# A change to a kernel

A Trainium2 kernel in raw Bass. Each change is traced through the code before it is run; then its result is given, and at the end why.

## The inputs

From the reference program:

~~~python
D_MODEL = 2048
BATCH = 1
SEQ = 512
DEPTH = 2
DEC_BATCH = 8
DEC_SEQ = 4
PAST_LEN = 4096
PAGE_SIZE = 128
PLE_DIM = 256
CONV_W = 4
EPS = 1e-6
N_EVEN = (DEPTH + 1) // 2
N_ODD = DEPTH // 2
DN_HEADS = 8
DN_DK = 128
DN_DV = 128
DN_W = DN_HEADS * DN_DV
DN_QKV = 2 * DN_HEADS * DN_DK + DN_W
DN_CHUNK = 64
GLA_HEADS = 4
GLA_DK = 128
GLA_DV = 256
GLA_KW = GLA_HEADS * GLA_DK
GLA_W = GLA_HEADS * GLA_DV
GLA_RANK = 16
GLA_GATE_NORM = 16.0
GLA_CHUNK = 16
AB_SIZES = (DN_QKV, DN_HEADS, DN_HEADS, DN_W, GLA_KW, GLA_KW, GLA_W, GLA_RANK, GLA_W)
AB_IN = sum(AB_SIZES)
AB_OUT = DN_W + GLA_W
SSD_HEADS = 16
SSD_HEADDIM = 64
SSD_W = SSD_HEADS * SSD_HEADDIM
SSD_GROUPS = 4
SSD_STATE = 64
SSD_XBC = SSD_W + 2 * SSD_GROUPS * SSD_STATE
SSD_CHUNK = 64
LRU_W = 1024
LRU_BLOCKS = 16
LRU_BS = LRU_W // LRU_BLOCKS
LRU_C = 8.0
CD_SIZES = (SSD_W, SSD_XBC, SSD_HEADS, LRU_W, LRU_W)
CD_IN = sum(CD_SIZES)
CD_OUT = SSD_W + LRU_W
kernel_name = 'hybrid_deltanet_gla_ssd_rglru_step'
~~~

The reference program's inputs, by name, type and shape:

~~~text
x_prompt: float32 [1, 512, 2048]
x_sample: float32 [8, 4, 2048]
state_dn: float32 [1, 8, 8, 128, 128]
state_dn_conv: float32 [1, 8, 3, 3072]
state_gla: float32 [1, 8, 4, 128, 256]
state_ssd: float32 [1, 8, 16, 64, 64]
state_ssd_conv: float32 [1, 8, 3, 1536]
state_lru: float32 [1, 8, 1024]
state_lru_conv: float32 [1, 8, 3, 1024]
p_prompt: float32 [2, 1, 512, 256]
p_sample: float32 [2, 8, 4, 256]
norm_g: float32 [2, 2048]
final_norm: float32 [2048]
ab_w_in: float32 [1, 2048, 7200]
dn_conv_w: float32 [1, 4, 3072]
dn_a_log: float32 [1, 8]
dn_dt_bias: float32 [1, 8]
dn_norm: float32 [1, 128]
gla_wa2: float32 [1, 16, 512]
gla_ba: float32 [1, 512]
gla_norm: float32 [1, 256]
ab_w_out: float32 [1, 2048, 2048]
cd_w_in: float32 [1, 2048, 4624]
ssd_conv_w: float32 [1, 4, 1536]
ssd_conv_b: float32 [1, 1536]
ssd_a_log: float32 [1, 16]
ssd_dt_bias: float32 [1, 16]
ssd_d: float32 [1, 16]
ssd_norm: float32 [1, 1024]
lru_conv_w: float32 [1, 4, 1024]
lru_conv_b: float32 [1, 1024]
lru_wa: float32 [1, 16, 64, 64]
lru_ba: float32 [1, 1024]
lru_wx: float32 [1, 16, 64, 64]
lru_bx: float32 [1, 1024]
lru_lambda: float32 [1, 1024]
cd_w_out: float32 [1, 2048, 2048]
ple_w_proj: float32 [2, 256, 2048]
ple_norm: float32 [2, 2048]
ple_w_gate: float32 [2, 2048, 2048]
~~~

## The kernel

This version passes the check below. Parts that the changes do not touch are left out, as marked.

~~~python
from contextlib import ExitStack
import concourse.bass as bass
from concourse import mybir
F32, F32R, BF16, U16 = mybir.dt.float32, mybir.dt.float32r, mybir.dt.bfloat16, mybir.dt.uint16
ALU = mybir.AluOpType
ACT = mybir.ActivationFunctionType
P = 128
D_MODEL, SEQ, NB, LS = 2048, 512, 8, 4
NS = NB * LS
T = SEQ + NS
NT = SEQ // P
KT = D_MODEL // P
# ... lines 13 to 20 left out
HALF = T // 2
D0 = SEQ - HALF
# ... lines 23 to 33 left out
    tiles = [("ab", 0, (AB_BETA, AB_A, AB_LR, AB_LR), "ab")]
    for h in range(DN_H):
        tiles += [("ab", 0, (c + P * h,), "ab") for c in (0, DN_W, 2 * DN_W, AB_Z)]
    for h in range(GLA_H):
        tiles += [("ab", 0, (c,), "ab") for c in (AB_GQ + P * h, AB_GK + P * h, AB_GV + 2 * P * h,
                                                   AB_GV + 2 * P * h + P, AB_GZ + 2 * P * h, AB_GZ + 2 * P * h + P)]
    tiles += [("abo", 0, (P * c,), "out0") for c in range(KT)]
    tiles += [("gate", 0, (P * c,), "gate0") for c in range(KT)]
    tiles += [("cd", 0, (CD_DT,), "cd")]
    tiles += [("cd", 0, (CD_XBC + SSD_W + P * c,), "cd") for c in range(4)]
    for p in range(SSD_H // 2):
        tiles += [("cd", 0, (c + P * p,), "cd") for c in (CD_XBC, 0)]
    for j in range(LRU_W // P):
        tiles += [("cd", 0, (c + P * j,), "cd") for c in (CD_XL, CD_ZL)]
    tiles += [("cdo", 0, (P * c,), "out1") for c in range(KT)]
    tiles += [("gate", 1, (P * c,), "gate1") for c in range(KT)]
# ... lines 50 to 64 left out
            ("o1", "gl_o1", 2), ("sb0", "gl_snew", 1), ("sb1", "gl_snew", 2), ("n", "gl_ln", 1)]
# ... lines 66 to 71 stand in the diff
UNITS = [("ab_rows", 0)] + [("dn", h) for h in range(DN_H)] + [("gla", h) for h in range(GLA_H)] + [("ab_tail", 0)]
UNITS_CD = [("cd_rows", 0), ("bc", 0)] + [("ssd", p) for p in range(SSD_H // 2)] + \
           [("lru", j) for j in range(LRU_W // P)] + [("cd_tail", 0)]
def group_table():
    order, count = [], {}
    def add(unit, name, reader, value):
# ... lines 78 to 101 left out
    for layer in range(2):
# ... lines 103 to 122 left out
        once(("norm", 1 + 2 * layer), "n", "nrm_ln")
        for i in range(2):
            once(("gate", layer), f"p{i}", "in_copied")
        for c in range(KT):
            once(("gate", layer), f"g{c}", "gate_read")
        once(("norm", 2 + 2 * layer), "n", "nrm_ln")
    for t in range(NT + 1):
        for i in range(2):
# ... lines 131 to 137 stand in the diff
dn_nwk dn_mwk dn_u dn_um dn_s dn_gs dn_snew dn_osq dn_o1 dn_rstd dn_y
# ... lines 139 to 143 left out
tail_copied tail_made nrm_y sp_sel ssd_stored y_stored0 y_stored1 p_loaded wp_loaded0 wp_loaded1 gate_sig gate_read gate_done out_copied zeroed consts_set masks_loaded""".split()
# ... lines 145 to 157 left out
def trunk(nc, I, O):
    with ExitStack() as ctx:
        def sb(name, shape, dt=F32):
            return ctx.enter_context(nc.sbuf_tensor(name, shape, dt))
        S = {n: ctx.enter_context(nc.semaphore("s_" + n)) for n in SEMS}
        psd = [ctx.enter_context(nc.psum_tensor(f"psd{i}", [P, 1024], F32)) for i in range(2)]
        psw = [ctx.enter_context(nc.psum_tensor(f"psw{i}", [P, 1024], F32)) for i in range(2)]
        xh, xl = sb("xh", [P, KT, T], F32R), sb("xl", [P, KT, T], F32R)
        arena = sb("arena", [P, KT * T])
        KH = KT // 2
        NW = 3
        w_raw = sb("w_raw", [P, NW, KH, P])
        w_hi, w_lo = sb("w_hi", [P, NW, KH, P], F32R), sb("w_lo", [P, NW, KH, P], F32R)
        raws = sb("raws", [P, 6 * T])
        stage = sb("stage", [P, 2, T])
        extra = sb("extra", [P, 4 * T])
        sbuf = sb("states", [P, 2048])
# ... lines 175 to 179 left out
        ident, ones = sb("ident", [P, P]), sb("ones", [P, P])
# ... lines 181 to 202 left out
        def hT(c):
            return arena[:, T * c:T * (c + 1)]
# ... lines 205 to 210 left out
        TILES = column_tiles()
# ... lines 212 to 214 left out
        first = {}
        for d, t in enumerate(TILES):
            first.setdefault(t[3], d)
        staged = {}
        count = [0, 0]
        for ph in ("ab", "cd"):
            for d in [d for d, t in enumerate(TILES) if t[3] == ph][1:]:
# ... lines 222 to 234 stand in the diff
            RAW["dn", h] = (d, 4)
            d += 4
        for h in range(GLA_H):
            RAW["gla", h] = (d, 6)
            d += 6
        d = first["cd"] + 1
        RAW["bc", 0] = (d, 4)
        d += 4
        for p in range(SSD_H // 2):
            RAW["ssd", p] = (d, 2)
            d += 2
        for j in range(LRU_W // P):
            RAW["lru", j] = (d, 2)
# ... lines 248 to 260 stand in the diff
                target[u, "end"] = last
        STORES = {"dn": 3, "gla": 3, "ab_tail": 6, "ssd": 2, "lru": 1, "cd_tail": 6}
        stored, total = {}, 0
        for u in UNITS + UNITS_CD:
            stored[u] = total
            n = STORES.get(u[0], 0)
# ... lines 267 to 289 left out
        def _(sp):
            for q in range(2 * len(TILES)):
                name, layer, starts, _ = TILES[q // 2]
                if q >= NW:
                    sp.wait_ge(S["lo_ready"], q - NW + 1)
                width = P // len(starts)
                for i, c in enumerate(starts):
                    src = W_DRAM[name][layer, 1024 * (q % 2):1024 * (q % 2) + 1024, c:c + width]
                    sp.dma_start(w_raw[:, q % NW, :, width * i:width * (i + 1)],
                                 src.rearrange("(k p) n -> p k n", p=P)).then_inc(S[f"w_landed{q % NW}"], 16)
        landed, c3 = [], [0, 0, 0]
        for q in range(2 * len(TILES)):
            c3[q % NW] += 16 * len(TILES[q // 2][2])
            landed.append(c3[q % NW])
        @block.tensor
# ... lines 305 to 327 stand in the diff
                    dense_slice(at[0])
                    at[0] += 1
            def group(u, name):
                if (u, name) in target:
                    fill(target[u, name])
                g = NO[u, name]
                if g >= 2:
                    _, _, reader, value = GROUPS[g - 2]
                    pe.wait_ge(S[reader], value)
                return psw[g % 2]
            def prompt_and_samples(W, lhsT, rhs, rows=P, **kw):
                pe.matmul(W[0:rows, 0:SEQ], lhsT, rhs[:, 0:SEQ], **kw)
                return pe.matmul(W[0:rows, SEQ:T], lhsT, rhs[:, SEQ:T], **kw)
# ... lines 341 to 347 left out
            def to_token_major(W, src):
                for t in range(NT):
# ... lines 350 to 365 stand in the diff
                st = slot(0)
# ... lines 367 to 376 left out
            def dn(h):
# ... lines 378 to 387 left out
                prompt_and_samples(W, ones[:, :], slot(3), start=True, stop=True).then_inc(S["work_ready"], 1)
                W = group(u, "ssk")
                prompt_and_samples(W, ones[:, :], slot(4), start=True, stop=True).then_inc(S["work_ready"], 1)
                sel = ident[0:DN_H, h:h + 1].broadcast_to([DN_H, P])
                W = group(u, "gbc")
                prompt_and_samples(W, sel, rowG[0:DN_H, :], start=True, stop=True).then_inc(S["work_ready"], 1)
                W = group(u, "bbc")
                prompt_and_samples(W, sel, rowB[0:DN_H, :], start=True, stop=True).then_inc(S["work_ready"], 1)
# ... lines 396 to 474 left out
                prompt_and_samples(W, ones[:, :], osq, start=True, stop=True).then_inc(S["work_ready"], 1)
# ... lines 476 to 550 left out
            def ssd(p):
# ... lines 552 to 566 left out
                prompt_and_samples(W, selp[0:SSD_H, :], rowG[0:SSD_H, :], start=True, stop=True).then_inc(S["work_ready"], 1)
# ... lines 568 to 601 left out
                if p % 2:
                    W = group(u, "n")
                    pe.wait_ge(S["sp_sq"], p + 1)
                    for e in range(2):
                        sq = raws[:, T * (2 + e):T * (3 + e)]
# ... lines 607 to 609 left out
            def lru(j):
                u = ("lru", j)
                bd = sbuf[:, 0:256].rearrange("p (i n) -> p i n", i=2)
                for i, name in enumerate("ri"):
# ... lines 614 to 617 left out
                    prompt_and_samples(W, bd[:, i, :], slot(0), start=True, stop=True).then_inc(S["work_ready"], 1)
# ... lines 619 to 626 left out
            def gate(layer):
# ... lines 628 to 631 left out
                for i in range(2):
                    W = group(u, f"p{i}")
                    if i == 0:
                        pe.wait_ge(S["p_loaded"], 32 * (layer + 1))
# ... lines 636 to 638 left out
                    mm.then_inc(S["work_ready"], 1)
# ... lines 640 to 646 stand in the diff
                        pe.matmul(W[:, 0:SEQ], wp[:, c % 2, k, :], pT[:, k, 0:SEQ], start=k == 0, stop=k == 1)
# ... lines 648 to 670 left out
            for t in range(NT + 1):
                _, n = tok(t)
                src = raws if t % 2 == 0 else sbuf
                for i in range(2):
# ... lines 675 to 677 left out
                    for c in range(8):
                        mm = pe.transpose(W[:, P * c:P * c + n], src[0:n, P * (8 * i + c):P * (8 * i + c) + P],
# ... lines 680 to 686 stand in the diff
                elif u[0] == "dn":
                    dn(u[1])
                elif u[0] == "gla":
# ... lines 690 to 692 left out
            fill(end_slice("out0"))
# ... lines 694 to 700 stand in the diff
                    pe.wait_ge(S["eg_rows"], 1)
# ... lines 702 to 706 left out
                elif u[0] == "bc":
# ... lines 708 to 718 left out
            pe.wait_ge(S["nrm_hi"], 4 * KT + KT)
# ... lines 720 to 727 left out
        def _(act):
            at, chained, evac = [0], [0], [0]
            def link(ins):
                chained[0] += 1
                ins.then_inc(S["act_chain"], 1)
                act.wait_ge(S["act_chain"], chained[0])
# ... lines 734 to 746 stand in the diff
                    if n > 16:
                        act.wait_ge(S[f"stage_stored{e}"], n - 16)
                    act.copy(stage[:, e, :], src).then_inc(S[f"dense_read{d % 2}"], 1)
                    act.wait_ge(S[f"dense_read{d % 2}"], d // 2 + 1)
                    act.dma_start(uT[i], stage[:, e, :]).then_inc(S[f"stage_stored{e}"], 16)
                else:
                    act.copy(rowlr[:, :], src).then_inc(S[f"dense_read{d % 2}"], 1)
# ... lines 754 to 766 stand in the diff
                g = NO[u, name]
                act.wait_ge(S["work_ready"], g + 1)
                return psw[g % 2]
            def skip(u, name):
                fill(target[u, name])
            def free(u):
                act.wait_ge(S["out_stored"], stored[u])
            def rstd_of(W, out, ready, value, done, ln):
# ... lines 775 to 791 stand in the diff
                    return
                for c in range(KT):
# ... lines 794 to 801 stand in the diff
                H = slice(0, DN_H)
# ... lines 803 to 818 left out
            def decays(W, dst, col, done):
                for t in range(NT):
                    act.activation(dst[:, P * t:P * t + P], W[:, P * t:P * t + P], ACT.Exp, bias=cols[:, t, col:col + 1])
                act.activation(dst[0:NS, SEQ:T], W[0:NS, SEQ:T], ACT.Exp, bias=cols[0:NS, NT, col:col + 1]).then_inc(done, 1)
            def dn(h):
# ... lines 824 to 834 left out
                act.activation(slot(3, 2), slot(0, 2), ACT.Square).then_inc(S["dn_sq"], 1)
# ... lines 836 to 869 left out
                act.activation(slot(4), W[:, 0:T], ACT.Square).then_inc(S["dn_osq"], 1)
                W = group(u, "n")
                rstd_of(W, slot(9), 1.0 / P, 3 * h + 3, S["dn_rstd"], S["dn_ln"])
            def gla(h):
# ... lines 874 to 905 left out
                for e in range(2):
                    W = group(u, f"o{e}")
                    act.activation(slot(9 + e), W[:, 0:T], ACT.Square).then_inc(S["gl_osq"], 1)
# ... lines 909 to 926 left out
            def ssd(p):
# ... lines 928 to 947 left out
                act.activation(raws[:, T * (2 + e):T * (3 + e)], extra[:, 1024 + T * e:1024 + T * (e + 1)],
                               ACT.Square).then_inc(S["sp_sq"], 1)
# ... lines 950 to 976 left out
            def y_split(layer):
                act.wait_ge(S["y_loaded"], 16 * (layer + 1))
# ... lines 979 to 984 stand in the diff
                for i in range(2):
                    W = group(u, f"p{i}")
# ... lines 987 to 998 stand in the diff
            split_hi(0)
            split_hi(1)
# ... lines 1001 to 1004 left out
            act.copy(pv[:, 2 * P:2 * P + 124], W[:, 2 * P:2 * P + 124]).then_inc(S["in_copied"], 1)
            W = group(u, "h0")
            act.copy(hist[:, 0:24, 0:24], W[:, 0:768].rearrange("p (i r) -> p i r", i=24)[:, :, 0:24]).then_inc(S["in_copied"], 1)
            W = group(u, "h1")
            act.copy(hist[:, 24:36, 0:24], W[:, 0:288].rearrange("p (i r) -> p i r", i=12))
            act.copy(hist[:, 36:44, 0:32], W[:, 512:768].rearrange("p (i r) -> p i r", i=8)).then_inc(S["in_copied"], 1)
            for t in range(NT + 1):
                c0, n = tok(t)
                for i in range(2):
                    W = group(u, f"x{t}{i}")
                    dst = arena[:, :].rearrange("p (c t) -> p c t", c=KT)[:, 8 * i:8 * i + 8, c0:c0 + n]
                    act.copy(dst, W[:, :].rearrange("p (c t) -> p c t", c=8)[:, :, 0:n]).then_inc(S["in_copied"], 1)
            act.wait_ge(S["in_copied"], 1)
# ... lines 1018 to 1022 left out
            for u in UNITS:
# ... lines 1024 to 1026 left out
                elif u[0] == "dn":
                    dn(u[1])
                elif u[0] == "gla":
                    gla(u[1])
                else:
                    fill(target[u, "start"])
# ... lines 1033 to 1045 stand in the diff
                    rows_tail(SSD_H, 2, small[H, 10:11], small[H, 11:12], rowlr)
                    act.activation(small[H, 16:20], rowG[H, 0:SEQ].rearrange("p (t i) -> p t i", t=NT)[:, :, P - 1], ACT.Exp)
# ... lines 1048 to 1052 left out
                elif u[0] == "bc":
                    bc()
                elif u[0] == "ssd":
                    ssd(u[1])
                elif u[0] == "lru":
                    lru(u[1])
                else:
# ... lines 1060 to 1066 stand in the diff
            for t in range(NT + 1):
                _, n = tok(t)
                dst = raws if t % 2 == 0 else sbuf
                for i in range(2):
                    W = group(("final", 0), f"y{t}{i}")
                    if t >= 2 and i == 0:
                        act.wait_ge(S[f"y_stored{t % 2}"], 16 * (t // 2))
                    act.copy(dst[0:n, 1024 * i:1024 * i + 1024], W[0:n, :]).then_inc(S["out_copied"], 1)
        @block.vector
        def _(dve):
            at, chained = [0], [0]
            def go(ins):
                chained[0] += 1
                ins.then_inc(S["dve_chain"], 1)
            def wait_chain():
                dve.wait_ge(S["dve_chain"], chained[0])
# ... lines 1083 to 1085 left out
            def split_lo(q):
                dve.wait_ge(S["hi_ready"], q + 1)
                dve.tensor_tensor(w_lo[:, q % NW], w_raw[:, q % NW], w_hi[:, q % NW].bitcast(F32),
                                  ALU.subtract).then_inc(S["lo_ready"], 1)
# ... lines 1090 to 1097 stand in the diff
                    fill(target[u, name])
                g = NO[u, name]
                dve.wait_ge(S["work_ready"], g + 1)
                return psw[g % 2]
            def skip(u, name):
                fill(target[u, name])
            def free(u):
                dve.wait_ge(S["out_stored"], stored[u])
            def norm(i, final=False):
                g = pvc(("norm_g", "ple_norm", "norm_g", "ple_norm", "final_norm")[i], (0, 0, 16, 16, 0)[i], 16)
                dve.wait_ge(S["nrm_rstd"], i + 1)
                if 0 < i < 4:
                    dve.wait_ge(S["slice_done"], (0, end_slice("out0"), end_slice("gate0"), end_slice("out1"))[i])
                for c in range(KT):
                    if final:
                        dve.scalar_tensor_tensor(hT(c), hT(c), g[:, c:c + 1], sbuf[:, 0:T], ALU.mult,
# ... lines 1114 to 1123 stand in the diff
                    if tap:
                        wait_chain()
                    for i in range(n):
                        x, y = raws[:, T * i:T * i + T], dst(i)
                        w = wcol(i, TAPS - 1 - tap)
                        if tap == 0:
                            go(dve.tensor_scalar(y[:, 0:SEQ], x[:, 0:SEQ], w, bcol(i) if bcol else None, ALU.mult,
                                                 *([ALU.add] if bcol else [])))
# ... lines 1132 to 1134 left out
                for tap in range(TAPS):
                    if tap:
                        wait_chain()
                    for i in range(n):
# ... lines 1139 to 1143 left out
                        elif tap == TAPS - 1 and i == n - 1:
                            dve.scalar_tensor_tensor(y, x, w, y, ALU.mult, ALU.add).then_inc(done, 1)
# ... lines 1146 to 1187 left out
            def rows_g(nh, n, bias, a):
                H = slice(0, nh)
                dve.wait_ge(S["rows_act"], 4 if n == 1 else 7)
                link(dve.tensor_scalar(slot(3)[H, :], a[H, :], bias, 0.0, ALU.add, ALU.max))
                link(dve.tensor_tensor(slot(3)[H, :], slot(3)[H, :], slot(2)[H, :], ALU.add))
# ... lines 1193 to 1195 left out
            def rows_ab():
# ... lines 1197 to 1203 stand in the diff
                rows_g(DN_H, 1, small[H, 0:1], slot(1))
# ... lines 1205 to 1210 left out
                dve.tensor_scalar(small[:, 41:42], cst[:, 1:2], 1.0, None, ALU.mult).then_inc(S["rows_ready"], 1)
# ... lines 1212 to 1218 stand in the diff
                go(dve.tensor_scalar(slot(0)[0:SSD_H, :], rowG[H, :], -1.0, None, ALU.mult))
# ... lines 1220 to 1224 left out
            def dn(h):
# ... lines 1226 to 1258 left out
                dve.tensor_tensor(TT[0:NS, SEQ:T], ident[0:NS, 0:NS], X[0:NS, SEQ:T], ALU.subtract).then_inc(S["dn_tt1"], 1)
# ... lines 1260 to 1287 left out
                def s_step(t):
# ... lines 1289 to 1291 left out
                    else:
                        dve.wait_ge(S["dn_s"], 4 * h + t)
                        dve.scalar_tensor_tensor(SS[:, P * t:P * t + P], SS[:, P * (t - 1):P * t],
                                                 eG[:, P * t + P - 1:P * t + P], W[:, 0:P], ALU.mult,
                                                 ALU.add).then_inc(S["dn_s"], 1)
# ... lines 1297 to 1299 left out
                dve.tensor_tensor(Snew, Snew, W[:, 0:1024], ALU.add).then_inc(S["dn_snew"], 1)
# ... lines 1301 to 1311 left out
            def gla(h):
# ... lines 1313 to 1322 left out
                dve.tensor_scalar(slot(2), W[:, 0:T], pvc("gla_ba", h), 0.0, ALU.add, ALU.min).then_inc(S["gl_m"], 1)
# ... lines 1324 to 1329 left out
                def exponents(l):
# ... lines 1331 to 1337 left out
                    if l >= 2:
                        dve.tensor_tensor(e[:, :, s:], g[:, :, s:], ref, ALU.subtract).then_inc(S["gl_ed"], 1)
                    else:
                        dve.tensor_tensor(e[:, :, s:], g[:, :, s:], ref, ALU.subtract).then_inc(S["gl_ed"], 1)
# ... lines 1342 to 1388 left out
                for i in range(2):
# ... lines 1390 to 1394 left out
                    half = sbuf[:, 1024 * i:1024 * i + 1024]
                    dve.tensor_tensor(half, half, W[:, 0:1024], ALU.add).then_inc(S["gl_snew"], 1)
# ... lines 1397 to 1411 left out
            def ssd(p):
# ... lines 1413 to 1457 left out
                dve.tensor_tensor(sbuf[hp, 1024:2048], sbuf[hp, 1024:2048], W[hp, 0:1024], ALU.add).then_inc(S["sp_snew"], 1)
# ... lines 1459 to 1463 left out
                dve.tensor_tensor(t1, W[:, 0:T], t1, ALU.add).then_inc(S["sp_o"], 1)
# ... lines 1465 to 1479 left out
            def lru(j):
# ... lines 1481 to 1501 left out
                link(dve.tensor_tensor(bs, bs, small[:, 32:40], ALU.add))
                dve.tensor_tensor_scan(hs, a, b, 0.0, ALU.mult, ALU.add).then_inc(S["lr_hs"], 1)
                dve.wait_ge(S["lr_hs"], j + 1)
# ... lines 1505 to 1518 stand in the diff
            def gate(layer):
# ... lines 1520 to 1526 stand in the diff
                    dve.tensor_tensor(e, e, W[:, 0:T], ALU.mult).then_inc(S["gate_read"], 1)
                    dve.wait_ge(S["gate_read"], KT * layer + c + 1)
                    dve.tensor_tensor(hT(c), hT(c), e, ALU.add).then_inc(S["gate_done"], 1)
            dve.memset(ones[:, :], 1.0)
            dve.memset(cst[:, 0:1], EPS)
            dve.memset(cst[:, 1:2], 1.0).then_inc(S["consts_set"], 1)
            split_lo(0)
# ... lines 1534 to 1537 left out
            link(dve.tensor_tensor(small[:, 56:64], small[:, 56:64], small[:, 48:56], ALU.add))
            link(dve.tensor_scalar(small[:, 56:64], small[:, 56:64], 8.0, None, ALU.mult))
            link(dve.tensor_scalar(small[:, 48:56], small[:, 56:64], -1.0, None, ALU.mult))
            norm(0)
# ... lines 1542 to 1548 stand in the diff
                elif u[0] == "gla":
                    gla(u[1])
                else:
                    fill(end_slice("ab"))
            y_split(0)
            out_proj(0)
            norm(1)
            gate(0)
            norm(2)
# ... lines 1558 to 1564 stand in the diff
                    bc()
                elif u[0] == "ssd":
                    ssd(u[1])
                elif u[0] == "lru":
                    lru(u[1])
                else:
                    fill(end_slice("cd"))
# ... lines 1572 to 1577 left out
        def _(pool):
            chained = [0]
            def link(ins):
                chained[0] += 1
                ins.then_inc(S["pool_chain"], 1)
                pool.wait_ge(S["pool_chain"], chained[0])
            def load_raws(u, n=None):
                d0, n = RAW[u]
                for e in range(2):
                    last = [staged[d][2] for d in range(d0, d0 + n) if staged[d][1] == e]
                    if last:
                        pool.wait_ge(S[f"stage_stored{e}"], last[-1])
# ... lines 1590 to 1632 left out
            for t in range(NT + 1):
                _, n = tok(t)
                dst = raws if t % 2 == 0 else sbuf
                if t >= 2:
                    pool.wait_ge(S["in_copied"], 3 + 2 * (t - 1))
# ... lines 1638 to 1650 stand in the diff
                wp = raws[:, 2368:2880].rearrange("p (s k n) -> p s k n", s=2, k=2)
                pool.dma_start(ptok[:, 0:NT, :], I["p_prompt"][layer, 0].rearrange("(t p) c -> p t c", p=P))\
                    .then_inc(S["p_loaded"], 16)
                pool.dma_start(ptok[0:NS, NT, :], I["p_sample"][layer].rearrange("b s c -> (b s) c")).then_inc(S["p_loaded"], 16)
                for c in range(KT):
                    if c >= 2:
                        pool.wait_ge(S["gate_read"], KT * layer + c - 1)
                    pool.dma_start(wp[:, c % 2], I["ple_w_proj"][layer, :, P * c:P * c + P]
                                   .rearrange("(k p) n -> p k n", p=P)).then_inc(S[f"wp_loaded{c % 2}"], 16)
            def dn(h):
                u = ("dn", h)
                pool.wait_ge(S["out_stored"], stored[u])
                load_raws(u)
                pool.dma_start(sbuf[:, 0:1024].rearrange("p (b e) -> p b e", b=NB),
# ... lines 1665 to 1669 left out
                pool.tensor_tensor(sbuf[:, 1024:2048].rearrange("p (b e) -> p b e", b=NB),
                                   sbuf[:, 0:1024].rearrange("p (b e) -> p b e", b=NB), ge, ALU.mult).then_inc(S["dn_gs"], 1)
                pool.wait_ge(S["dn_snew"], h + 1)
                pool.dma_start(O["dn_s"][0, :, h].rearrange("b d e -> d b e"),
                               sbuf[:, 1024:2048].rearrange("p (b e) -> p b e", b=NB)).then_inc(S["out_stored"], 16)
                pool.wait_ge(S["dn_s"], 4 * h + 4)
                pool.dma_start(O["dn_p"][0, 0, h], extra[:, 640 + 384:640 + 512]).then_inc(S["out_stored"], 16)
                pool.wait_ge(S["dn_y"], h + 1)
                pool.dma_start(yT[h], slot(6)).then_inc(S["out_stored"], 16)
            def gla(h):
# ... lines 1680 to 1691 left out
                pool.dma_start(O["gla_p"][0, 0, h], extra[:, 768:1024]).then_inc(S["out_stored"], 16)
# ... lines 1693 to 1695 left out
            def ssd(p):
# ... lines 1697 to 1727 left out
                if p % 2:
                    pool.wait_ge(S["sp_out"], p // 2 + 1)
                    pool.dma_start(yT[p - 1:p + 1].rearrange("c p t -> p c t"),
                                   extra[:, 1024:1024 + 2 * T].rearrange("p (c t) -> p c t", c=2)).then_inc(S["out_stored"], 16)
            def lru(j):
# ... lines 1733 to 1743 left out
                tails(x, 36 + j)
# ... lines 1745 to 1750 stand in the diff
                    dn(u[1])
                elif u[0] == "gla":
                    gla(u[1])
                elif u[0] == "ab_tail":
                    pool.memset(small[0:1, 42:43], 0.0).then_inc(S["tail_made"], 1)
                    for n in range(3):
                        pool.wait_ge(S["tail_copied"], n + 1)
                        cs = slice(1024 * n, 1024 * n + 1024)
                        pool.dma_start(O["dnc_p"][0, 0, :, cs], raws[0:3, cs]).then_inc(S["out_stored"], 16)
# ... lines 1760 to 1766 stand in the diff
                    pool.wait_ge(S["gate_done"], KT)
                    load_raws(u)
                    sample_rows(u, 4, lambda i: 32 + i, S["bc_smp"])
                elif u[0] == "ssd":
                    ssd(u[1])
                elif u[0] == "lru":
# ... lines 1773 to 1776 left out
                elif u[0] == "cd_tail":
# ... lines 1778 to 1785 left out
                        .then_inc(S["out_stored"], 16)
# ... lines 1787 to 1793 stand in the diff
                pool.wait_ge(S["out_copied"], 2 * t + 2)
                dst = O["y_p"][0, P * t:P * t + P] if t < NT else O["y_s"].rearrange("b s d -> (b s) d")
                pool.dma_start(dst, src[0:n, 0:D_MODEL]).then_inc(S[f"y_stored{t % 2}"], 16)
# ... lines 1797 to 1834 left out
def kernel(**inputs):
# ... lines 1836 to 1845 left out
    for name, shape in _OUTS:
        O[name] = nc.dram_tensor(f"out_{name}_dram", shape, F32, kind="ExternalOutput").ap()
# ... lines 1848 to 1850 left out
~~~

## The check

Each version is built for the chip and then run in the instruction-level simulator with its race detector on. The run must end, and the outputs must be finite and agree with the reference within bounds. A version can fail by a data race, a semaphore race, a deadlock, NaN or inf, wrong values, a read of memory that it has not written, or a refusal by the build. The simulator fills memory that was never written with NaN and refuses most reads of bytes that still belong to an earlier tile.

## Change 1, to the kernel above

~~~diff
--- before.py
+++ after.py
@@ -66,6 +66,7 @@
 def ssd_groups(p):
     return [("dmA", "sp_D", 1), ("dmB", "sp_D", 2), ("ebc", "sp_ebc", 1), ("xt", "sp_v", 1), ("sP", "sp_s", 1),
             ("ss", "sp_snew", 1), ("i", "sp_i", 1), ("o", "sp_o", 1)] + ([("n", "sp_ln", 1)] if p % 2 else [])
+FILL = {}
 PER_UNIT = {"dn_ln": 3, "dn_x": 6, "dn_t": 5, "dn_tt": 6, "dn_u": 5, "dn_s": 4, "gl_at": 8, "gl_v": 2, "gl_o1": 2,
             "gl_snew": 2, "gl_um": 2, "gl_ed": 7, "gl_E": 7, "gl_qkt": 7, "gl_osq": 2, "sp_D": 2, "bc_b": 2,
             "bc_cb": 4, "tail_copied": 1, "nrm_ln": 1}
@@ -131,7 +132,7 @@
             once(("final", 0), f"y{t}{i}", "out_copied")
     return order
 SEMS = """w_landed0 w_landed1 w_landed2 hi_ready lo_ready slice_done dense_read0 dense_read1 stage_stored0 stage_stored1
-act_chain dve_chain pool_chain act_evac work_ready in_copied nrm_sq nrm_ln nrm_rstd nrm_tmp nrm_hi x_ready nrm_out
+act_chain dve_chain pool_chain act_evac work_ready in_copied nrm_sq nrm_ln nrm_rstd nrm_tmp nrm_hi x_ready0 x_ready1 sq_added sq_summed
 consts_loaded params_loaded rows_loaded x_loaded0 x_loaded1 h_stored y_loaded h_loaded
 rows_copied rows_act rows_dve rows_ready pool_rows eg_rows u_loaded s_loaded out_stored
 dn_smp dn_conv dn_silu dn_sq dn_ln dn_rs dn_eg dn_kb dn_D dn_at dn_tt1 dn_qkt dn_t1 dn_kend dn_bv dn_x dn_t dn_tt
@@ -222,13 +223,15 @@
                 e = sum(count) % 2
                 count[e] += 1
                 staged[d] = (d - first[ph] - 1, e, 16 * count[e])
-        NSL = 4 * len(TILES)
+        SL = KT
+        NSL = SL * len(TILES)
+        XPH = (0, 2, 3, 5)
         phases = ["ab", "out0", "gate0", "cd", "out1", "gate1"]
         def first_slice(ph):
-            return 4 * first[ph]
+            return SL * first[ph]
         def end_slice(ph):
             i = phases.index(ph) + 1
-            return 4 * first[phases[i]] if i < len(phases) else NSL
+            return SL * first[phases[i]] if i < len(phases) else NSL
         RAW = {}
         d = first["ab"] + 1
         for h in range(DN_H):
@@ -248,13 +251,14 @@
             d += 2
         target = {}
         for ph, units in (("ab", UNITS), ("cd", UNITS_CD)):
-            last = 4 * (first[ph] + 1)
+            last = SL * (first[ph] + 1)
             for i, u in enumerate(units):
-                nxt = [4 * (RAW[v][0] + RAW[v][1]) for v in units[i + 1:] if v in RAW]
-                end = min(nxt[0] + 1, end_slice(ph)) if nxt else end_slice(ph)
+                nxt = [SL * (RAW[v][0] + RAW[v][1]) for v in units[i + 1:] if v in RAW]
+                end = min(nxt[0] + 2, end_slice(ph)) if nxt else end_slice(ph)
                 mine = [n for (v, n, _, _) in GROUPS if v == u]
+                weight = [FILL.get((u[0], n), FILL.get(u[0], 1.0)) for n in mine]
                 for j, n in enumerate(mine):
-                    target[u, n] = last + (end - last) * (j + 1) // len(mine)
+                    target[u, n] = last + int((end - last) * sum(weight[:j + 1]) / sum(weight) + 1e-6)
                 target[u, "start"] = last
                 if mine or u[0] in RAW:
                     last = max(last, end)
@@ -305,23 +309,21 @@
         def _(pe):
             at = [0]
             def dense_slice(n):
-                d, s = n // 4, n % 4
-                q, r = n // 2, (n // 2) % NW
+                d, k = n // SL, n % SL
+                q, r = n // KH, (n // KH) % NW
                 ph = phases.index(TILES[d][3])
-                if s == 0:
-                    if d >= 2:
-                        pe.wait_ge(S[f"dense_read{d % 2}"], d // 2)
+                if k == 0 and d >= 2:
+                    pe.wait_ge(S[f"dense_read{d % 2}"], d // 2)
                 if d == first[TILES[d][3]]:
-                    pe.wait_ge(S["x_ready"], KT * ph + 4 * s + 4)
-                if s % 2 == 0:
+                    pe.wait_ge(S[f"x_ready{k % 2}"], KH * ph + k // 2 + 1)
+                if k % KH == 0:
                     pe.wait_ge(S["lo_ready"], q + 1)
                 out = psd[d % 2]
-                for k in range(4 * s, 4 * s + 4):
-                    for i, (w, x) in enumerate(((w_hi, xh), (w_hi, xl), (w_lo, xh))):
-                        for half in range(2):
-                            mm = pe.matmul(out[:, D0 + HALF * half:D0 + HALF * (half + 1)], w[:, r, k % KH, :],
-                                           x[:, k, HALF * half:HALF * (half + 1)],
-                                           start=(k == 0 and i == 0), stop=(k == KT - 1 and i == 2))
+                for i, (w, x) in enumerate(((w_hi, xh), (w_hi, xl), (w_lo, xh))):
+                    for half in range(2):
+                        mm = pe.matmul(out[:, D0 + HALF * half:D0 + HALF * (half + 1)], w[:, r, k % KH, :],
+                                       x[:, k, HALF * half:HALF * (half + 1)],
+                                       start=(k == 0 and i == 0), stop=(k == KT - 1 and i == 2))
                 mm.then_inc(S["slice_done"], 1)
             def fill(to):
                 while at[0] < to:
@@ -350,16 +352,9 @@
                     pe.transpose(W[:, P * t:P * t + P], src[:, P * t:P * t + P], ident[:, :])
                 return pe.transpose(W[0:NS, SEQ:SEQ + P], src[:, SEQ:T], ident[:, :])
             def norm(i):
-                u = ("norm", i)
-                W = group(u, "n")
-                for c in range(KT):
-                    pe.wait_ge(S["nrm_sq"], KT * i + c + 1)
-                    sq = extra[:, T * (c % 2):T * (c % 2) + T]
-                    pe.matmul(W[:, 0:SEQ], ones[:, :], sq[:, 0:SEQ], start=c == 0, stop=c == KT - 1)
-                    mm = pe.matmul(W[:, SEQ:T], ones[:, :], sq[:, SEQ:T], start=c == 0, stop=c == KT - 1)
-                    if c < KT - 1:
-                        mm.then_inc(S["nrm_out"], 1)
-                mm.then_inc(S["work_ready"], 1)
+                W = group(("norm", i), "n")
+                pe.wait_ge(S["sq_added"], i + 1)
+                prompt_and_samples(W, ones[:, :], sbuf[:, T:2 * T], start=True, stop=True).then_inc(S["work_ready"], 1)
             def columns_of_rows(u):
                 W = group(u, "c0")
                 pe.wait_ge(S["rows_ready"], 1 if u[0] == "ab_rows" else 2)
@@ -640,7 +635,7 @@
                 _, _, reader, value = GROUPS[NO[u, "p1"]]
                 pe.wait_ge(S[reader], value)
                 for c in range(KT):
-                    fill(first_slice(f"gate{layer}") + 4 * c + 4)
+                    fill(first_slice(f"gate{layer}") + SL * (c + 1))
                     W = group(u, f"g{c}")
                     pe.wait_ge(S[f"wp_loaded{c % 2}"], 16 * (8 * layer + c // 2 + 1))
                     for k in range(2):
@@ -680,7 +675,7 @@
                                           ident[0:n, 0:n])
                     mm.then_inc(S["work_ready"], 1)
             norm(0)
-            fill(4)
+            fill(SL)
             for u in UNITS:
                 if u[0] == "ab_rows":
                     columns_of_rows(u)
@@ -694,7 +689,7 @@
             norm(1)
             gate(0)
             norm(2)
-            fill(first_slice("cd") + 4)
+            fill(first_slice("cd") + SL)
             for u in UNITS_CD:
                 if u[0] == "cd_rows":
                     W = group(u, "eg")
@@ -734,13 +729,13 @@
             def split_hi(q):
                 act.wait_ge(S[f"w_landed{q % NW}"], landed[q])
                 if q >= NW:
-                    act.wait_ge(S["slice_done"], 2 * (q - NW) + 2)
+                    act.wait_ge(S["slice_done"], KH * (q - NW + 1))
                 act.copy(w_hi[:, q % NW], w_raw[:, q % NW]).then_inc(S["hi_ready"], 1)
             def evacuate(d):
                 evac[0] = d + 1
                 if TILES[d][3] not in ("ab", "cd"):
                     return
-                act.wait_ge(S["slice_done"], 4 * d + 4)
+                act.wait_ge(S["slice_done"], SL * (d + 1))
                 src = psd[d % 2][:, D0:D0 + T]
                 if d in staged:
                     i, e, n = staged[d]
@@ -754,13 +749,13 @@
             def fill(to):
                 while at[0] < to:
                     n = at[0]
-                    if n % 2 == 0 and n // 2 + 2 < NSL // 2:
-                        split_hi(n // 2 + 2)
-                    if n % 4 == 0 and n > 0 and evac[0] < n // 4:
-                        evacuate(n // 4 - 1)
+                    if n % KH == 0 and n // KH + 2 < NSL // KH:
+                        split_hi(n // KH + 2)
+                    if n % SL == 1 and evac[0] < n // SL:
+                        evacuate(n // SL - 1)
                     at[0] += 1
-                if to in (end_slice("ab"), end_slice("cd")) and evac[0] < to // 4:
-                    evacuate(to // 4 - 1)
+                if to in (end_slice("ab"), end_slice("cd")) and evac[0] < to // SL:
+                    evacuate(to // SL - 1)
             def group(u, name):
                 if (u, name) in target:
                     fill(target[u, name])
@@ -775,17 +770,21 @@
                 act.activation(out, W[:, 0:T], ACT.Ln, bias=cst[:, 0:1], scale=ready).then_inc(ln, 1)
                 act.wait_ge(ln, value)
                 act.activation(out, out, ACT.Exp, scale=-0.5).then_inc(done, 1)
+            def square(i, c):
+                if c >= 3:
+                    act.wait_ge(S["sq_summed"], (KT - 2) * i + c - 2)
+                if i % 2:
+                    d = first[f"out{i // 2}"] + c
+                    act.wait_ge(S[f"dense_read{d % 2}"], d // 2 + 1)
+                elif i:
+                    act.wait_ge(S["gate_done"], KT * (i // 2 - 1) + c + 1)
+                dst = sbuf[:, T:2 * T] if c == 0 else extra[:, T * (2 + c % 2):T * (3 + c % 2)]
+                act.activation(dst, hT(c), ACT.Square).then_inc(S["nrm_sq"], 1)
             def norm(i, final=False):
-                for c in range(KT):
-                    if c >= 2:
-                        act.wait_ge(S["nrm_out"], (KT - 1) * i + c - 1)
-                    if i in (0,):
-                        act.wait_ge(S["in_copied"], 13)
-                    elif i in (1, 3):
-                        act.wait_ge(S[f"dense_read{(first[f'out{i // 2}'] + c) % 2}"], (first[f"out{i // 2}"] + c) // 2 + 1)
-                    else:
-                        act.wait_ge(S["gate_done"], KT * (i // 2))
-                    act.activation(extra[:, T * (c % 2):T * (c % 2) + T], hT(c), ACT.Square).then_inc(S["nrm_sq"], 1)
+                if i == 0:
+                    act.wait_ge(S["in_copied"], 10)
+                    for c in range(KT):
+                        square(i, c)
                 W = group(("norm", i), "n")
                 rstd_of(W, sbuf[:, 0:T], 1.0 / D_MODEL, i + 1, S["nrm_rstd"], S["nrm_ln"])
                 if final:
@@ -794,8 +793,7 @@
                     act.wait_ge(S["nrm_tmp"], KT * i + c + 1)
                     act.copy(xh[:, c, :], extra[:, T * (2 + c % 2):T * (3 + c % 2)]).then_inc(S["nrm_hi"], 1)
             def rows_ab():
-                fill(4)
-                fill(5)
+                fill(SL + 2)
                 act.wait_ge(S["rows_loaded"], 16 * ROW_DMAS)
                 act.wait_ge(S["h_stored"], 16)
                 act.wait_ge(S["dense_read0"], 1)
@@ -979,6 +977,12 @@
                 act.wait_ge(S["slice_done"], end_slice(("ab", "cd")[layer]))
                 for c in range(KT):
                     act.copy(xh[:, c, :], hT(c)).then_inc(S["nrm_y"], 1)
+            def out_proj(layer):
+                for c in range(KT):
+                    fill(SL * (first[f"out{layer}"] + c + 1))
+                    if c:
+                        square(2 * layer + 1, c - 1)
+                square(2 * layer + 1, KT - 1)
             def gate(layer):
                 u = ("gate", layer)
                 pT = raws[:, 1280:1280 + 2 * T].rearrange("p (k t) -> p k t", k=2)
@@ -987,12 +991,15 @@
                     act.copy(pT[:, i, :], W[:, 0:T]).then_inc(S["in_copied"], 1)
                 for c in range(KT):
                     d = first[f"gate{layer}"] + c
-                    fill(4 * d + 4)
-                    act.wait_ge(S["slice_done"], 4 * d + 4)
+                    fill(SL * (d + 1))
+                    act.wait_ge(S["slice_done"], SL * (d + 1))
                     if c >= 2:
                         act.wait_ge(S["gate_done"], KT * layer + c - 1)
                     act.activation(extra[:, T * (c % 2):T * (c % 2) + T], psd[d % 2][:, D0:D0 + T],
                                    ACT.Sigmoid).then_inc(S[f"dense_read{d % 2}"], 1)
+                    if c:
+                        square(2 * layer + 2, c - 1)
+                square(2 * layer + 2, KT - 1)
             act.dma_start(ident[:, :], I["cf"]).then_inc(S["consts_loaded"], 16)
             act.wait_ge(S["consts_set"], 1)
             act.wait_ge(S["zeroed"], 1)
@@ -1033,13 +1040,13 @@
                     fill(end_slice("ab"))
                     tail(u, 0)
             y_split(0)
-            fill(end_slice("out0"))
+            out_proj(0)
             norm(1)
             gate(0)
             norm(2)
             for u in UNITS_CD:
                 if u[0] == "cd_rows":
-                    fill(first_slice("cd") + 5)
+                    fill(first_slice("cd") + SL + 2)
                     act.wait_ge(S["h_stored"], 32)
                     act.wait_ge(S[f"dense_read{first['cd'] % 2}"], first["cd"] // 2 + 1)
                     H = slice(0, SSD_H)
@@ -1060,7 +1067,7 @@
                     fill(end_slice("cd"))
                     tail(u, 3)
             y_split(1)
-            fill(end_slice("out1"))
+            out_proj(1)
             norm(3)
             gate(1)
             norm(4, final=True)
@@ -1090,8 +1097,8 @@
             def fill(to):
                 while at[0] < to:
                     n = at[0]
-                    if n % 2 == 0 and n // 2 + 2 < NSL // 2:
-                        split_lo(n // 2 + 2)
+                    if n % KH == 0 and n // KH + 2 < NSL // KH:
+                        split_lo(n // KH + 2)
                     at[0] += 1
             def group(u, name):
                 if (u, name) in target:
@@ -1114,10 +1121,14 @@
                                                  ALU.mult).then_inc(S["nrm_hi"], 1)
                         continue
                     tmp = extra[:, T * (2 + c % 2):T * (3 + c % 2)]
+                    if c >= 2:
+                        dve.wait_ge(S[f"x_ready{c % 2}"], KH * XPH[i] + c // 2)
                     dve.scalar_tensor_tensor(tmp, hT(c), g[:, c:c + 1], sbuf[:, 0:T], ALU.mult,
                                              ALU.mult).then_inc(S["nrm_tmp"], 1)
-                    dve.wait_ge(S["nrm_hi"], KT * i + c + 1)
-                    dve.tensor_tensor(xl[:, c, :], tmp, xh[:, c, :].bitcast(F32), ALU.subtract).then_inc(S["x_ready"], 1)
+                    if c % 2 == 0:
+                        dve.wait_ge(S["nrm_hi"], KT * i + c + 1)
+                        dve.tensor_tensor(xl[:, c, :], tmp, xh[:, c, :].bitcast(F32), ALU.subtract)\
+                           .then_inc(S["x_ready0"], 1)
             def conv(n, wcol, bcol, dst, smp_ready, value, done):
                 for tap in range(TAPS):
                     sh = tap
@@ -1197,7 +1208,7 @@
                 dve.wait_ge(S["h_stored"], 16)
                 dve.memset(slot(0), 0.0).then_inc(S["dve_chain"], 1)
                 chained[0] += 1
-                fill(4)
+                fill(SL)
                 H = slice(0, DN_H)
                 dve.wait_ge(S["rows_act"], 4)
                 wait_chain()
@@ -1212,7 +1223,7 @@
             def rows_cd():
                 dve.wait_ge(S["h_stored"], 32)
                 link(dve.memset(slot(0), 0.0))
-                fill(first_slice("cd") + 4)
+                fill(first_slice("cd") + SL)
                 H = slice(0, SSD_H)
                 dve.wait_ge(S["rows_act"], 7)
                 rows_g(SSD_H, 2, small[H, 10:11], rowlr)
@@ -1505,14 +1516,14 @@
                 dve.wait_ge(S["lr_z"], j + 1)
                 dve.tensor_tensor(slot(8), hs, raws[:, T:2 * T], ALU.mult).then_inc(S["lr_y"], 1)
             def y_split(layer):
-                for c in range(KT):
+                for c in range(0, KT, 2):
                     dve.wait_ge(S["nrm_y"], KT * layer + c + 1)
-                    dve.tensor_tensor(xl[:, c, :], hT(c), xh[:, c, :].bitcast(F32), ALU.subtract).then_inc(S["x_ready"], 1)
+                    dve.tensor_tensor(xl[:, c, :], hT(c), xh[:, c, :].bitcast(F32), ALU.subtract).then_inc(S["x_ready0"], 1)
             def out_proj(layer):
                 for c in range(KT):
                     d = first[f"out{layer}"] + c
-                    fill(4 * d + 4)
-                    dve.wait_ge(S["slice_done"], 4 * d + 4)
+                    fill(SL * (d + 1))
+                    dve.wait_ge(S["slice_done"], SL * (d + 1))
                     dve.wait_ge(S["h_loaded"], 16 * (layer + 1))
                     dve.tensor_tensor(hT(c), hT(c), psd[d % 2][:, D0:D0 + T], ALU.add)\
                        .then_inc(S[f"dense_read{d % 2}"], 1)
@@ -1520,7 +1531,7 @@
                 u = ("gate", layer)
                 for c in range(KT):
                     d = first[f"gate{layer}"] + c
-                    fill(4 * d + 4)
+                    fill(SL * (d + 1))
                     W = group(u, f"g{c}")
                     dve.wait_ge(S[f"dense_read{d % 2}"], d // 2 + 1)
                     e = extra[:, T * (c % 2):T * (c % 2) + T]
@@ -1542,7 +1553,7 @@
             for u in UNITS:
                 if u[0] == "ab_rows":
                     rows_ab()
-                    fill(5)
+                    fill(SL + 2)
                     skip(u, "c0")
                 elif u[0] == "dn":
                     dn(u[1])
@@ -1558,7 +1569,7 @@
             for u in UNITS_CD:
                 if u[0] == "cd_rows":
                     rows_cd()
-                    fill(first_slice("cd") + 5)
+                    fill(first_slice("cd") + SL + 2)
                     skip(u, "eg")
                     skip(u, "c0")
                 elif u[0] == "bc":
@@ -1638,13 +1649,31 @@
                 src = I["x_prompt"][0, P * t:P * t + P] if t < NT else I["x_sample"].rearrange("b s d -> (b s) d")
                 pool.dma_start(dst[0:n, 0:D_MODEL], src).then_inc(S[f"x_loaded{t % 2}"], 16)
             arena3 = arena[:, :].rearrange("p (c t) -> p c t", c=KT)
+            def norm(i, final=False):
+                acc = sbuf[:, T:2 * T]
+                for c in range(1, KT):
+                    pool.wait_ge(S["nrm_sq"], KT * i + c + 1)
+                    if c > 1:
+                        pool.wait_ge(S["sq_summed"], (KT - 2) * i + c - 1)
+                    pool.tensor_tensor(acc, acc, extra[:, T * (2 + c % 2):T * (3 + c % 2)], ALU.add)\
+                        .then_inc(S["sq_summed"] if c < KT - 1 else S["sq_added"], 1)
+                if final:
+                    return
+                for c in range(1, KT, 2):
+                    pool.wait_ge(S["nrm_hi"], KT * i + c + 1)
+                    pool.tensor_tensor(xl[:, c, :], extra[:, T * (2 + c % 2):T * (3 + c % 2)], xh[:, c, :].bitcast(F32),
+                                       ALU.subtract).then_inc(S["x_ready1"], 1)
             def store_h(i):
-                pool.wait_ge(S["x_ready"], KT * (1 if i == 0 else 4))
+                pool.wait_ge(S["x_ready0"], KH * (1 if i == 0 else 4))
                 pool.dma_start(hD.rearrange("c p t -> p c t"), arena3).then_inc(S["h_stored"], 16)
             def mix_to_out(layer, units):
                 pool.wait_ge(S["out_stored"], stored[UNITS_CD[0]] if layer == 0 else stored["end"])
                 pool.dma_start(arena3, yT.rearrange("c p t -> p c t")).then_inc(S["y_loaded"], 16)
-                pool.wait_ge(S["x_ready"], KT * (2 if layer == 0 else 5))
+                for c in range(1, KT, 2):
+                    pool.wait_ge(S["nrm_y"], KT * layer + c + 1)
+                    pool.tensor_tensor(xl[:, c, :], hT(c), xh[:, c, :].bitcast(F32), ALU.subtract).then_inc(S["x_ready1"], 1)
+                for i in range(2):
+                    pool.wait_ge(S[f"x_ready{i}"], KH * (2 if layer == 0 else 5))
                 pool.dma_start(arena3, hD.rearrange("c p t -> p c t")).then_inc(S["h_loaded"], 16)
             def load_p(layer):
                 ptok = raws[:, 0:1280].rearrange("p (t c) -> p t c", t=NT + 1)
@@ -1745,6 +1774,7 @@
                 link(pool.tensor_copy(hist[:, 36 + j, 27:28], hs[:, SEQ - 1:SEQ]))
                 link(pool.tensor_copy(hist[:, 36 + j, 28:36], hs[:, SEQ:T].rearrange("p (b i) -> p b i", b=NB)[:, :, LS - 1]))
                 pool.dma_start(yT[8 + j], slot(8)).then_inc(S["out_stored"], 16)
+            norm(0)
             store_h(0)
             for u in UNITS:
                 if u[0] == "dn":
@@ -1760,7 +1790,9 @@
                         pool.dma_start(O["dnc_s"][0].rearrange("b r c -> (b r) c")[:, cs], raws[3:27, cs])\
                             .then_inc(S["out_stored"], 16)
             mix_to_out(0, UNITS)
+            norm(1)
             load_p(0)
+            norm(2)
             store_h(1)
             for u in UNITS_CD:
                 if u[0] == "bc":
@@ -1787,7 +1819,9 @@
                     pool.dma_start(O["lru_p"][0], raws[27:28, l0:l0 + LRU_W]).then_inc(S["out_stored"], 16)
                     pool.dma_start(O["lru_s"][0], raws[28:36, l0:l0 + LRU_W]).then_inc(S["out_stored"], 16)
             mix_to_out(1, UNITS_CD)
+            norm(3)
             load_p(1)
+            norm(4, final=True)
             for t in range(NT + 1):
                 _, n = tok(t)
                 src = raws if t % 2 == 0 else sbuf
~~~

### Trace

1. Hunks in order.
- `FILL = {}` is added. SEMS drops `x_ready` and `nrm_out` and gains `x_ready0`, `x_ready1`, `sq_added`, `sq_summed`.
- Slices per tile go from 4 to `SL = KT` = 16. `XPH` is added, targets are weighted, and `end` is `nxt + 2`.
- PE `dense_slice` does one k per slice. PE `norm` is one reduction of `sbuf[:, T:2T]`.
- ACT `split_hi`, `evacuate` and `fill` are rescaled. `square` is new. `norm` keeps the squares only for i = 0, with `in_copied` 10 in place of 13.
- ACT `out_proj` is new, and ACT `gate` carries squares.
- DVE `fill` is rescaled. `norm`, `y_split` and `out_proj` do only the even xl chunks or new counts.
- Pool gains `norm`, sums the squares into `sbuf[:, T:2T]` and makes the odd xl chunks. `mix_to_out` likewise. The calls are `norm(0)`; `norm(1)`, `load_p(0)`, `norm(2)`; `norm(3)`, `load_p(1)`, `norm(4)`.

2. Dense counters. A w slot holds 8 k-steps, so q = n // 8 and r = q % 3. `split_hi(q)` waits `slice_done` >= 8*(q-2), the end of load q-3. For q = 3 that is 8, slices 0..7. `evacuate(n // SL - 1)` runs at n % 16 == 1, and `fill(SL + 2)` = 18 passes n = 17, so tile 0 is evacuated before `dense_read0` >= 1 is waited on. These counts agree.

3. `x_ready` phases. PE at k waits `x_ready{k%2}` >= 8*ph + k//2 + 1: k = 0 gives 1 and k = 15 gives 8. DVE supplies 8 even and Pool 8 odd increments in each of norm 0, y_split 0, norm 1, norm 2, y_split 1, norm 3. So `XPH = (0, 2, 3, 5)` is right. For tmp reuse at c = 2 the wait is 8*XPH + 1, the subtraction of chunk 0. At c = 15 it is +7, that of chunk 13. It closes.

4. Do the squares race with the sums? Chunk c writes extra slot 2 + c%2. For c >= 3 it waits `sq_summed` >= 14*i + c-2, the sum of chunk c-2. Pool increments `sq_summed` for c = 1..14 and `sq_added` for c = 15, so 14 per norm is right. Pool's c = 2 waits 14*i + 1 on its own accumulator. Tmp writes in DVE come after `nrm_rstd`, hence after PE, hence after `sq_added`. Pool fp32 adds touch SBUF only, so PSUM is not involved.

5. `act.wait_ge(S["in_copied"], 10)`: three increments precede the x copies (Pool's `3 + 2 * (t - 1)` agrees), so all ten x copies reach 13. Value 10 covers up to x30. The x41 copy needed PE to have seen x31 done (11). Copies x40 and x41 carry 12 and 13, and x40 writes the last 32 columns that `square(0, 0)` reads. Is that unordered? Lines 1018 to 1022 lie between and are left out. A wait there on a later ACT instruction would cover both, since the passing code lets one increment cover two `hist` copies. The Trainium skill's "VectorE: DVE Perf Modes" page warns that issue order alone does not protect a read after write on one engine. The printed lines do not decide this, so it stays a possible race.

6. `sbuf[:, T:2T]` is columns 544..1087. In norm 0 it overwrites the x tile t = 3. ACT waited for the `work_ready` of x31 by then, so PE has read it. In norm 1, ACT has waited `y_loaded`, behind `out_stored` of all units. In norm 2 PE's read of norm 1 was waited on through `work_ready`. `rstd_of` uses columns 0..543. Nothing overlaps.

7. Norm 1 liveness. ACT `out_proj(0)` does `square(1, c-1)` after `fill`, waiting on a `dense_read` that DVE raises once per tile. From c = 3 it needs `sq_summed` >= 14 + c-2. Pool is then past `mix_to_out(0)`, whose waits on `nrm_y` and both `x_ready` do not depend on these squares, and it is inside `norm(1)`. Progress holds. Its odd xl loop waits `nrm_hi` from ACT `norm(1)`, which also runs.

8. Gate 0 liveness. Does Pool serve the sums of norm 2 when ACT wants them? ACT in `gate`, trip c: sigmoid c, then `square(2, c - 1)`.
- c = 1: `square(2, 0)` waits `gate_done` >= 1.
- c = 2 and c = 3: `square(2, 1)` and `square(2, 2)` carry no `sq_summed` wait.
- c = 4: sigmoid 4, then `square(2, 3)` waits `sq_summed` >= 14*2 + 1 = 29.
After norm 1 the value is 28. The increment to 29 comes from the first add of Pool `norm(2)`.

9. Where is Pool at that moment? Its stream is `norm(1)`, `load_p(0)`, `norm(2)`. `load_p` has `if c >= 2: pool.wait_ge(S["gate_read"], KT * layer + c - 1)` for c up to 15, so it leaves only after `gate_read` >= 14. `gate_read` is raised by DVE in `e, e, W[:, 0:T]`, after `dense_read` shows sigmoid c. With ACT stopped after sigmoid 4, DVE finishes chunks 0..4 and `gate_read` stops at 5. Pool passes c = 6 (needs 5) and stops at c = 7 (needs 6).

10. Can another path break the cycle? `gate_read` has only the DVE gate as its incrementer, and chunk 5 needs sigmoid 5, which follows `square(2, 3)` in ACT's stream. `sq_summed` has only Pool as its incrementer, placed after the wp loop. Each engine takes its waits in program order. The cycle is ACT on `sq_summed` 29, Pool on `gate_read` 6, DVE on `dense_read` of gate chunk 5. PE can run at most a little ahead and raises none of these. Before the change the squares of norm 2 stood after the whole gate, so the wp loop met no such wait. The cycle is independent of timing.

11. The same shape recurs with `load_p(1)` and `norm(4, final=True)`, but is never reached. `store_h(0)` waits `x_ready0` only and reads the arena, which is not rewritten until later waits.

12. Weighing. Step 5 is a possible race that left-out lines may well close. Steps 8 to 10 give a stop on every schedule, inside gate 0 at chunk 4. The forecast is a deadlock between ACT, Pool and DVE.

Verdict before the run: it deadlocks (chance of passing: 3 in 100).

### Result

The version deadlocked.

~~~text
DeadlockException: Deadlock detected!
simulate(): machine quiescent with 42 timeline(s) still parked — deadlock:
  core 0 I-11134: parked on SemWait { wait: SyncWait { sync_type: semaphore, id: 104, ant_name: Some("s_lo_ready"), wait_mode: sem_ge_imm, wait_value: Some(159), wait_reg: None }, receive_overhead_ns: 29 }
  core 0 I-1
~~~

## Trying a fix

Steps 8 to 10 found this cycle. The 159 on `s_lo_ready` belongs to PE's q = 158 or SP's q = 161; the cut message does not say which. Both await `split_lo(158)`, hence ACT's `split_hi(158)` behind `square(2, 3)`. Pool must add squares inside `load_p`, for both layers.

~~~diff
--- before.py
+++ after.py
@@ -1650,12 +1650,14 @@
                 pool.dma_start(dst[0:n, 0:D_MODEL], src).then_inc(S[f"x_loaded{t % 2}"], 16)
             arena3 = arena[:, :].rearrange("p (c t) -> p c t", c=KT)
+            def add_square(i, c):
+                acc = sbuf[:, T:2 * T]
+                pool.wait_ge(S["nrm_sq"], KT * i + c + 1)
+                if c > 1:
+                    pool.wait_ge(S["sq_summed"], (KT - 2) * i + c - 1)
+                pool.tensor_tensor(acc, acc, extra[:, T * (2 + c % 2):T * (3 + c % 2)], ALU.add)\
+                    .then_inc(S["sq_summed"] if c < KT - 1 else S["sq_added"], 1)
             def norm(i, final=False):
-                acc = sbuf[:, T:2 * T]
-                for c in range(1, KT):
-                    pool.wait_ge(S["nrm_sq"], KT * i + c + 1)
-                    if c > 1:
-                        pool.wait_ge(S["sq_summed"], (KT - 2) * i + c - 1)
-                    pool.tensor_tensor(acc, acc, extra[:, T * (2 + c % 2):T * (3 + c % 2)], ALU.add)\
-                        .then_inc(S["sq_summed"] if c < KT - 1 else S["sq_added"], 1)
+                for c in range(KT - 2 if i in (2, 4) else 1, KT):
+                    add_square(i, c)
                 if final:
                     return
@@ -1687,4 +1689,6 @@
                     pool.dma_start(wp[:, c % 2], I["ple_w_proj"][layer, :, P * c:P * c + P]
                                    .rearrange("(k p) n -> p k n", p=P)).then_inc(S[f"wp_loaded{c % 2}"], 16)
+                    if c >= 3:
+                        add_square(2 * layer + 2, c - 2)
             def dn(h):
                 u = ("dn", h)
~~~

After weight load c, Pool adds square c - 2, so `square(2, 3)` finds 29 after load 3. That add needs only gate chunk c - 2 and sigmoid c - 1, neither of which needs a load after c. The loop adds chunks 1 to 13 and `norm` adds 14 and 15, keeping fourteen `sq_summed` increments and one `sq_added`. The risk is a race the stop hid, foremost the `in_copied` 10 of step 5; the run did get past that point. Chance of passing: 77 in 100.

The patched version passed the check.

The run confirms that the cycle is gone, for `load_p(1)` too; it was not run on a chip. It is a cure: each sum is still made once. It adds an order: from c = 3 on, weight load c + 1 stands behind the add of square c - 2. The forecast's "needs only" is too narrow: that add also waits for Pool's previous add. The "must" before the diff is too strict: squares that ACT makes only after its whole gate loop, as before the change, would not form this cycle either.

## Why change 1 failed

The rule comes from the code: each stream meets its waits in order, so an add that another engine's loop needs cannot stand behind waits fed by later trips of that loop. Before the change PE summed the squares, and Pool had no part in them. The Trainium skill's "Debugging Trainium Hangs" page counts unsatisfiable semaphore waits among the causes of hangs, so a chip would hang too (not run).

The trace in hindsight. Steps 8 and 9 decided it, with the counts of both semaphores.

Step 10 is false in "DVE on `dense_read` of gate chunk 5". DVE runs `fill(SL * (d + 1))` first. With d = 78 that reaches `split_lo(158)`, which waits `hi_ready` >= 159 while the value is 158. DVE parks there, still behind ACT, so the cycle stands. Step 4 is inexact for chunk 0, whose square goes to `sbuf[:, T:2 * T]` and not to `extra`; the counts in that step do not change.

The doubt in step 5 rested on left-out lines. The patched version keeps `in_copied` 10, so the check did not object to it; the chip is not settled by that. The second cycle in step 11, at `load_p(1)`, stood in the failing version's code and is closed by the same lines.

To carry over. When work that waits on another engine's counter is moved into a loop, check that the other engine's stream raises that counter before any wait that needs a later trip of the same loop. Recount the values at the first trip that carries the wait.
